# A change to a kernel

A Trainium2 kernel in Tile for eight cores. Each change is traced through the code before it is run; then its result is given, and at the end why.

## The inputs

From the reference program:

~~~python
D_MODEL = 2048
BATCH = 1
SEQ = 256
DEPTH = 1
GRID_W = 64
GM_GROUPS = 8
GM_HEAD = 128
GM_WIDTH = GM_GROUPS * GM_HEAD
CHUNK = 128
NA_HEADS = 16
NA_HEAD_DIM = 64
NA_WIDTH = NA_HEADS * NA_HEAD_DIM
NA_KR = 8
NA_KC = 16
N_BRANCH = 2
IN_COLS = 2 * GM_WIDTH + 3 * NA_WIDTH + N_BRANCH * D_MODEL
D_FF = 5504
CONV_W = 3
RMS_EPS = 1e-6
LN_EPS = 1e-5
NEG_INF = -1e30
kernel_name = "hybrid_gmlp_natten_convffn_encoder"
_drawn_inputs = setup_float32
def setup_float32(seed: int = 0) -> dict:
    key = jax.random.key(0)
    ks = jax.random.split(key, 17)
    f32 = jnp.float32
    n = lambda k, s: jax.random.normal(k, s, f32)
    return {
        "x": n(ks[0], (BATCH, SEQ, D_MODEL)),
        "norm_mix": 1.0 + 0.1 * n(ks[1], (DEPTH, D_MODEL)),
        "w_in": n(ks[2], (DEPTH, D_MODEL, IN_COLS)) * D_MODEL ** -0.5,
        "gm_ln_g": 1.0 + 0.1 * n(ks[3], (DEPTH, GM_WIDTH)),
        "gm_ln_b": 0.01 * n(ks[4], (DEPTH, GM_WIDTH)),
        "gm_w_s": n(ks[5], (DEPTH, GM_GROUPS, CHUNK, CHUNK)) * CHUNK ** -0.5,
        "gm_b_s": 1.0 + 0.1 * n(ks[6], (DEPTH, GM_GROUPS, CHUNK)),
        "na_rpb": 0.5 * n(ks[7], (DEPTH, NA_HEADS, 2 * NA_KR - 1, 2 * NA_KC - 1)),
        "w_branch": n(ks[8], (DEPTH, GM_WIDTH + NA_WIDTH, D_MODEL)) * GM_WIDTH ** -0.5,
        "w_out": n(ks[9], (DEPTH, D_MODEL, D_MODEL)) * D_MODEL ** -0.5,
        "norm_ffn": 1.0 + 0.1 * n(ks[10], (DEPTH, D_MODEL)),
        "w_up": n(ks[11], (DEPTH, D_MODEL, 2 * D_FF)) * D_MODEL ** -0.5,
        "conv_k": n(ks[12], (DEPTH, CONV_W, 2 * D_FF)) * CONV_W ** -0.5,
        "conv_b": 0.01 * n(ks[13], (DEPTH, 2 * D_FF)),
        "w_down": n(ks[14], (DEPTH, D_FF, D_MODEL)) * D_FF ** -0.5,
        "norm_final": 1.0 + 0.1 * n(ks[15], (D_MODEL,)),
    }
def setup_float32(seed=0):
    import zlib
    import numpy as np
    out = dict(_drawn_inputs(seed))
    spreads = {}
    factors = {'gm_ln_b': 8.0, 'conv_b': 8.0}
    for name, (base, spread) in spreads.items():
        noise = np.random.default_rng([zlib.crc32(name.encode()), seed]).standard_normal(out[name].shape)
        drawn = base * np.exp(spread * noise) if base else spread * noise
        out[name] = __import__('jax').numpy.asarray(drawn.astype(out[name].dtype))
    for name, factor in factors.items():
        out[name] = (out[name] * factor).astype(out[name].dtype)
    return out
def setup_inputs():
    return {k: jnp.asarray(v).astype(jnp.bfloat16) for k, v in setup_float32(0).items()}
~~~

## The kernel

This version passes the check below. Parts that the changes do not touch are left out, as marked.

~~~python
import numpy as np
from concourse import mybir, bass
BF = mybir.dt.bfloat16
F32 = mybir.dt.float32
ACT = mybir.ActivationFunctionType
ALU = mybir.AluOpType
AX = mybir.AxisListType
ALL = ("core_a", "core_b", "hbm")
GROUPS = [list(range(8))]
D = 2048
KT = 16
FF = 5504
FC = 688
NEG = -1e30
def input_shard_spec():
    return {
        "gm_ln_g": (None, ALL),
        "gm_ln_b": (None, ALL),
        "gm_w_s": (None, ALL, None, None),
        "gm_b_s": (None, ALL, None),
        "na_rpb": (None, ALL, None, None),
        "w_branch": (None, None, ALL),
        "w_out": (None, None, ALL),
        "norm_ffn": (None, ALL),
        "w_down": (None, None, ALL),
        "norm_final": (ALL,),
    }
def _constants():
    eye = np.eye(128, dtype=np.float32)
    rev = np.zeros((128, 128), dtype=np.float32)
    mask = np.zeros((128, 64), dtype=np.float32)
    for p in range(128):
        c = 63 - (p % 64)
        rev[p, (p // 64) * 64 + c] = 1.0
# ... lines 35 to 41 stand in the diff
    x = ins["x"][0]
    w_in = ins["w_in"][0]
    w_up = ins["w_up"][0]
    conv_k = ins["conv_k"][0]
    conv_b = ins["conv_b"]
    const_d = nc.inline_tensor(_constants().astype(mybir.dt.np(BF)))
    with tc.sbuf_pool(name="wts", bufs=1) as wts, \
            tc.sbuf_pool(name="per", bufs=1) as per, \
            tc.sbuf_pool(name="rot", bufs=2) as rot, \
            tc.psum_pool(name="ps", bufs=1) as ps, tc.manual_schedule():
        early_cm = tc.sbuf_pool(name="early", bufs=1)
        early = early_cm.__enter__()
        def big(shape, dt=F32, name="big"):
# ... lines 55 to 70 stand in the diff
        ident2 = per.tile([128, 128], BF, name="ident2")
        ones_f = per.tile([128, 128], F32, name="ones_f")
        ones_b = per.tile([128, 1], BF, name="ones_b")
        onesr = per.tile([1, 128], BF, name="onesr")
        neghalf = per.tile([128, 2], F32, name="neghalf")
        vecn = per.tile([19, 128], BF, name="vecn")
        vec = per.tile([128, 19], F32, name="vec")
        xn = early.tile([128, 2, D], BF, name="xn")
        xT = early.tile([128, KT, 256], BF, name="xT")
        xs = per.tile([128, 2, 256], BF, name="xs")
        bias = per.tile([128, 2, 6, 64], BF, name="bias")
        wsn = per.tile([128, 128], BF, name="wsn")
        wsT = per.tile([128, 128], BF, name="wsT")
        lnb = per.tile([128, 128], BF, name="lnb")
        bsr = per.tile([1, 128], BF, name="bsr")
        gfin = per.tile([128, 256], BF, name="gfin")
        ckn = per.tile([44, 128], BF, name="ckn")
        ck = per.tile([128, 44], F32, name="ck")
        st_all = per.tile([128, 8, 2, 6], F32, name="st_all")
        y_all = [per.tile([128, 8, 256], BF, name="y_all%d" % b) for b in range(2)]
        m_all = [per.tile([128, 8, 2, 128], BF, name="m_all%d" % a) for a in range(2)]
        h_all = [per.tile([128, 8, 2, 128], BF, name="h_all%d" % a) for a in range(2)]
        q_all = [per.tile([128, 8, 1], F32, name="q_all%d" % a) for a in range(2)]
        window = []
        stream = []
        small_loads = []
        held = []
        SYNC = mybir.DependencyInfo(mybir.DependencyClass.Sync, mybir.DependencyReason.DATA)
        def pump(n, depth=4):
            for _ in range(min(n, len(stream))):
                o_, i_ = stream.pop(0)
                ins_ = nc.sync.dma_start(out=o_, in_=i_).ins
                if len(window) >= depth:
                    tc.add_manual_dep(ins_, window[-depth].name, SYNC, reason="pace")
                while held:
                    tc.add_manual_dep(ins_, held.pop().name, SYNC, reason="behind the send")
                window.append(ins_)
                if small_loads:
                    o_, i_ = small_loads.pop(0)
                    nc.sync.dma_start(out=o_, in_=i_)
        nc.scalar.dma_start(out=vecn[0:16, :], in_=ins["norm_mix"][0].rearrange("(k p) -> k p", p=128))
        nc.scalar.dma_start(out=cst[:], in_=const_d[:])
        nc.scalar.dma_start(out=vecn[16:18, :], in_=ins["norm_ffn"][0].rearrange("(k p) -> k p", p=128))
        nc.scalar.dma_start(out=vecn[18:19, :], in_=ins["gm_ln_g"][:, :])
        for hf in range(2):
            for a in range(2):
                nc.sync.dma_start(out=xn[:, a, hf * 1024:(hf + 1) * 1024],
                                  in_=x[a * 128:(a + 1) * 128, hf * 1024:(hf + 1) * 1024])
        pid = nc.sync.partition_id()
        w_in_v = w_in.rearrange("(k p) f -> p k f", p=128)
        w_up_v = w_up.rearrange("(k p) f -> p k f", p=128)
        wbr_v = ins["w_branch"][0].rearrange("(b r p) f -> p b r f", p=128, r=8)
        wout_v = ins["w_out"][0].rearrange("(k p) f -> p k f", p=128)
        w_down = ins["w_down"][0]
        wd_r = w_down.rearrange("(r q) f -> r q f", r=8)
        def load_in(t, off, width):
            for i in range(0, KT, 4):
                stream.append((t[:, i:i + 4], w_in_v[:, i:i + 4, bass.ds(pid * width + off, width)]))
        def load_br(b):
# ... lines 130 to 140 stand in the diff
        stream.append((xs[:], x.rearrange("(a p) f -> p a f", p=128)[:, :, bass.ds(pid * 256, 256)]))
        for i in range(4):
            stream.append((wout[:, i * 4:(i + 1) * 4], wout_v[:, i * 4:(i + 1) * 4]))
        for w, off, n, nk in ((wu0, 0, 256, 4), (wu1, 256, 432, 2)):
# ... lines 145 to 156 stand in the diff
                        (lnb[:], ins["gm_ln_b"][0:1, :].broadcast_to([128, 128])),
                        (bsr[:], ins["gm_b_s"][0])]
# ... lines 159 to 179 stand in the diff
            for j in range(2):
                for a in range(2):
                    nc.tensor.transpose(tp[:, j, a * 128:(a + 1) * 128],
                                        xn[:, a, (k + j) * 128:(k + j + 1) * 128], identb)
            return tp
        def xevac(k, tp):
            if k % 4 == 0:
                nc.vector.tensor_tensor(xT[:, k:k + 2, :], tp[:],
                                        vec[:, k:k + 2].unsqueeze(2).broadcast_to([128, 2, 256]), ALU.mult)
            else:
                for j in range(2):
                    nc.scalar.activation(xT[:, k + j, :], tp[:, j], ACT.Copy, scale=vec[:, k + j:k + j + 1])
        vps = small([128, 16], BF, name="vps")
        nc.tensor.transpose(vps[:], vecn[0:16, :], identb[0:16, 0:16])
        nc.vector.tensor_copy(vec[:, 0:16], vps[:])
        for k in range(0, KT, 2):
            xevac(k, xpose(k))
        square(0)
        square(1)
        nc.vector.tensor_tensor(rs[:], ss[:, :, 0], ss[:, :, 1], ALU.add)
        nc.vector.tensor_scalar(rs[:], rs[:], 1.0 / D, 1e-6, ALU.mult, ALU.add)
        nc.gpsimd.tensor_tensor(rs[:], rs[:], neghalf[:], ALU.pow)
        nc.vector.tensor_scalar(ident2[:], cst[:, 0:128], 2.0, None, ALU.mult)
        def bcast_rows(dst, cols):
            diag = rot.tile([128, 2, 128], F32, name="diag")
            for a in range(2):
                nc.vector.tensor_scalar(diag[:, a], cst[:, 0:128], cols[:, a:a + 1], None, ALU.mult)
            bp = small([128, 256], name="bp")
            nc.tensor.matmul(bp[:], lhsT=ones_f[:], rhs=diag[:].rearrange("p a t -> p (a t)"), start=True, stop=True)
            nc.vector.tensor_copy(dst, bp[:])
# ... lines 210 to 223 stand in the diff
                    pump(after)
            return send
        with cc_ctx as cc:
            send = sender(cc)
            def nat(w):
                p = big([128, 2, 128], name="nat")
                for a in range(2):
                    for k in range(KT):
                        nc.tensor.matmul(p[:, a], lhsT=xT[:, k, a * 128:(a + 1) * 128], rhs=w[:, k],
                                         start=k == 0, stop=k == KT - 1)
                return p
            def tr(w, lo, hi):
                p = big([128, 256], name="tr")
                for k in range(KT):
                    nc.tensor.matmul(p[:hi - lo], lhsT=w[:, k, lo:hi], rhs=xT[:, k, :], start=k == 0, stop=k == KT - 1)
                return p
            vgp = nat(wp["vg"])
            vg = per.tile([128, 2, 128], F32, name="vg")
            st = per.tile([128, 2, 6], F32, name="st")
            for a in range(2):
                nc.scalar.activation(vg[:, a], vgp[:, a], ACT.Gelu_apprx_tanh, scale=rs[:, a:a + 1])
            for a in range(2):
                nc.vector.bn_stats(st[:, a], vg[:, a])
            send(st_all[:], st[:])
            th = per.tile([128, 2, 2, 2, 128], BF, name="th")
            def gate_out(gp, dst, rb):
# ... lines 250 to 295 stand in the diff
            gadd = per.tile([128, 128], F32, name="gadd")
            nc.vector.tensor_copy(gadd[:], addp[:])
# ... lines 298 to 343 stand in the diff
                        nc.tensor.matmul(gbp[a][:, m], lhsT=wg["gb"][:, k, m * 128:(m + 1) * 128],
                                         rhs=xT[:, k, a * 128:(a + 1) * 128], start=k == 0, stop=k == KT - 1)
            def gate_b_out(a):
                gt = rot.tile([128, 2, 128], F32, name="gt")
                nc.vector.tensor_tensor(gt[:], gbp[a][:],
                                        rbc[:, a * 128:(a + 1) * 128].unsqueeze(1).broadcast_to([128, 2, 128]),
                                        ALU.mult)
                nc.scalar.activation(th[:, a, 1], gt[:], ACT.Tanh, scale=0.5)
            gbp = [big([128, 2, 128], name="gbp") for a in range(2)]
            for g in range(2):
                off = g * FF
                small_loads.extend([
                    (ckn[g * 15:g * 15 + 15, :],
                     conv_k[:, bass.ds(pid * FC + off, 640)].rearrange("t (m c) -> t m c", c=128)),
                    (ckn[30:33, g * 64:g * 64 + 48], conv_k[:, bass.ds(pid * FC + off + 640, 48)]),
                    (ckn[33 + g * 5:38 + g * 5, :],
                     conv_b[0, bass.ds(pid * FC + off, 640)].rearrange("(m c) -> m c", c=128)),
                    (ckn[43:44, g * 64:g * 64 + 48], conv_b[:, bass.ds(pid * FC + off + 640, 48)])])
            small_loads.append((gfin[:], ins["norm_final"][:].unsqueeze(0).broadcast_to([128, 256])))
            def branch(a, b):
                bp = big([128, 2, 128], name="brp")
                for m in range(2):
                    for r in range(8):
                        nc.tensor.matmul(bp[:, m], lhsT=wbr[:, b, r, m * 128:(m + 1) * 128],
                                         rhs=y_all[b][:, r, a * 128:(a + 1) * 128], start=r == 0, stop=r == 7)
                mg = rot.tile([128, 2, 128], F32, name="mg%d" % b)
                nc.vector.scalar_tensor_tensor(mg[:].rearrange("p m t -> p (m t)"),
# ... lines 371 to 376 stand in the diff
                for h in range(2):
                    for kt in range(2):
                        nc.tensor.transpose(pt[:, h, kt], pe_[:, 2 * t + h, kt * 128:(kt + 1) * 128], identb)
                pT = rot.tile([128, 2, 2, 128], BF, name="pT")
                nc.vector.tensor_copy(pT[:], pt[:])
                pTs.append(pT)
            mga = [branch(0, 0)]
            for t in range(2):
                op = small([128, 128], name="op")
                for h in range(2):
                    hs = slice(h * 64, (h + 1) * 64)
                    for kt in range(2):
# ... lines 389 to 398 stand in the diff
                    gate_b(1, [0, 1])
                    gate_b_out(1)
                mgb = branch(a, 1)
                nc.vector.tensor_tensor(msend[a][:], mga[a][:], mgb[:], ALU.add)
# ... lines 403 to 408 stand in the diff
            hg = per.tile([128, 2], F32, name="hg")
            nc.vector.tensor_scalar(hg[:], vec[:, 16:18], 0.5, None, ALU.mult)
            r2 = per.tile([128, 256], F32, name="r2")
            def qsum(a):
                qps = small([128, 1], name="qps")
                for m in range(2):
                    nc.tensor.matmul(qps[:], lhsT=sqx[a][:, m], rhs=ones_b[:], start=m == 0, stop=m == 1)
                qs = rot.tile([128, 1], F32, name="qs")
                nc.vector.tensor_copy(qs[:], qps[:])
                send(q_all[a][:], qs[:], "R p f -> S p R f", after=(None, 100)[a])
            for a in range(2):
                ts_ = slice(a * 128, (a + 1) * 128)
                xp = big([128, 2, 128], name="xp")
                for m in range(2):
                    ms = slice(m * 128, (m + 1) * 128)
                    nc.tensor.matmul(xp[:, m], lhsT=xs[:, a, ms], rhs=ident2[:], start=True, stop=False)
                    for k in range(KT):
                        nc.tensor.matmul(xp[:, m], lhsT=wout[:, k, ms], rhs=m_all[a][:, k // 2, k % 2],
                                         start=False, stop=k == KT - 1)
                nc.scalar.activation(hsend[a][:, 0], xp[:, 0], ACT.Copy, scale=hg[:, 0:1])
                nc.vector.tensor_scalar(hsend[a][:, 1], xp[:, 1], hg[:, 1:2], None, ALU.mult)
                if a == 1:
                    qsum(0)
                send(h_all[a][:], hsend[a][:], after=(3, None)[a])
                nc.scalar.activation(sqx[a][:], xp[:], ACT.Square, scale=0.5)
                nc.vector.tensor_scalar(x2[:, :, ts_], xp[:], 0.5, None, ALU.mult)
            def up_mm(dst, w, a, ks=range(KT)):
                for k in ks:
                    nc.tensor.matmul(dst, lhsT=w(k), rhs=h_all[a][:, k // 2, k % 2], start=k == 0, stop=k == KT - 1)
            def wslice(j, g):
                w = (wu0, wu0, wu1, wu1, wu1)[j]
                lo = (0, 128, 0, 128, 256)[j]
                return lambda k: w[:, k, g, lo:lo + 128]
            pair_ps = {j: big([128, 2, 256], name="upp") for j in range(2)}
            def up_half(j, g, a):
                up_mm(pair_ps[j][:, g, a * 128:(a + 1) * 128], wslice(j, g), a)
            up_mm(pair_ps[0][:, 0, 0:128], wslice(0, 0), 0, range(0, 8))
            qsum(1)
            up_mm(pair_ps[0][:, 0, 0:128], wslice(0, 0), 0, range(8, KT))
# ... lines 448 to 459 stand in the diff
                            shared_outs=[t[:] for t in [*a_all, a_tail, *f_all, *r_all]], sems=12)
        send = sender(cc2.__enter__())
        def row_rstd(dst, src_all):
            tmp = rot.tile([128, 8], F32, name="tmp")
            nc.vector.tensor_scalar(tmp[:], src_all[:].rearrange("p r f -> p (r f)"), 1.0 / D, 1e-6 / 8, ALU.mult,
                                    ALU.add)
            nc.vector.tensor_reduce(dst, tmp[:], AX.X, ALU.add)
            nc.gpsimd.tensor_tensor(dst, dst, neghalf[:, 0:1], ALU.pow)
        ckp = small([128, 44], BF, name="ckp")
        nc.tensor.transpose(ckp[:], ckn[:], identb[0:44, 0:44])
        nc.vector.tensor_copy(ck[:], ckp[:])
        sbuf = [late.tile([128, 2, 258], F32, name="s%d" % i) for i in range(3)]
        for s in sbuf:
            nc.vector.memset(s[:, :, 0:1], 0.0)
            nc.vector.memset(s[:, :, 257:258], 0.0)
        def conv_mid(c, s, g, cols):
            nc.scalar.activation(c, s[:, g, 1:257], ACT.Identity, bias=ck[:, cols[3]:cols[3] + 1],
                                 scale=ck[:, cols[1]:cols[1] + 1])
        def conv_sides(c, s, g, cols):
            for i, lo in ((0, 0), (2, 2)):
                nc.vector.scalar_tensor_tensor(c, s[:, g, lo:lo + 256], ck[:, cols[i]:cols[i] + 1], c,
                                               ALU.mult, ALU.add)
        up_half(0, 1, 0)
        up_half(0, 1, 1)
        rr_ = per.tile([128, 2], F32, name="rr_")
        for a in range(2):
            row_rstd(rr_[:, a:a + 1], q_all[a])
        bcast_rows(r2[:], rr_)
        up_half(1, 1, 0)
        up_half(1, 1, 1)
        def cols(j, g):
            return [g * 15 + j, g * 15 + 5 + j, g * 15 + 10 + j, 33 + g * 5 + j]
        def start_pair(j):
            s = sbuf[j % 3]
            nc.vector.tensor_tensor(s[:, :, 1:257], pair_ps[j][:], r2[:].unsqueeze(1).broadcast_to([128, 2, 256]),
                                    ALU.mult)
            c = lrot.tile([128, 2, 256], F32, name="c")
            for g in range(2):
                conv_mid(c[:, g], s, g, cols(j, g))
            return c
        def finish_pair(j, c):
            for g in range(2):
                conv_sides(c[:, g], sbuf[j % 3], g, cols(j, g))
            tt = lrot.tile([128, 256], F32, name="tt")
            nc.scalar.activation(tt[:], c[:, 0], ACT.Silu)
            asend = lrot.tile([128, 256], BF, name="asend")
            nc.gpsimd.tensor_tensor(asend[:], tt[:], c[:, 1], ALU.mult)
            send(a_all[j][:], asend[:], "R p f -> S p R f")
        c0 = start_pair(0)
        c1 = start_pair(1)
        finish_pair(0, c0)
        finish_pair(1, c1)
        for j in range(2, 5):
            pair_ps[j] = big([128, 2, 256], name="upp")
        for j in range(2, 5):
            up_half(j, 0, 0)
            up_half(j, 0, 1)
        for j in range(2, 5):
            up_half(j, 1, 0)
            up_half(j, 1, 1)
        for g in range(2):
            nc.vector.tensor_copy(wmx[:, :, g * 64:g * 64 + 48], wu1[:, :, g, 384:432])
        mp_ = big([128, 256], name="mixp")
        for a in range(2):
            up_mm(mp_[:, a * 128:(a + 1) * 128], lambda k: wmx[:, k], a)
        c2 = start_pair(2)
        c3 = start_pair(3)
        finish_pair(2, c2)
        c4 = start_pair(4)
        finish_pair(3, c3)
        s = sbuf[2]
        nc.vector.tensor_tensor(s[:, 0, 1:257], mp_[:], r2[:], ALU.mult)
        cm = lrot.tile([128, 2, 256], F32, name="c")
        mcols = [30, 31, 32, 43]
        conv_mid(cm[:, 0], s, 0, mcols)
        finish_pair(4, c4)
        conv_sides(cm[:, 0], s, 0, mcols)
        cv = lrot.tile([48, 256], F32, name="cv")
        nc.scalar.copy(cv[:], cm[64:112, 0])
        ttm = lrot.tile([128, 256], F32, name="tt")
        nc.scalar.activation(ttm[0:48], cm[0:48, 0], ACT.Silu)
        tsend = per.tile([48, 256], BF, name="tsend")
        nc.vector.tensor_tensor(tsend[:], ttm[0:48], cv[:], ALU.mult)
        for i in range(3):
            send(a_tail[:, i], tsend[i * 16:(i + 1) * 16, :], "R p f -> S (R p) f")
        dps = [big([128, 256], name="dp") for a in range(2)]
        def dn_mm(a, r, j):
            nc.tensor.matmul(dps[a][:], lhsT=a_all[j][:, r, a * 128:(a + 1) * 128], rhs=wdm[:, r, j], start=False,
                             stop=False, skip_group_check=True)
        def dn(a, js):
            ts_ = slice(a * 128, (a + 1) * 128)
            for j in js:
                if j == "res":
                    for m in range(2):
                        nc.tensor.matmul(dps[a][:, m * 128:(m + 1) * 128], lhsT=x2[:, m, ts_], rhs=identb,
                                         start=m == 0, stop=False, skip_group_check=True)
                elif j == "tail":
                    for i in range(3):
                        nc.tensor.matmul(dps[a][:], lhsT=a_tail[:, i, ts_], rhs=wdt[:, i], start=False,
                                         stop=i == 2, skip_group_check=True)
# ... lines 560 to 563 left out
        fss = [rot.tile([128, 1], F32, name="fss") for a in range(2)]
        def dn_out(a):
            fq = lrot.tile([128, 256], BF, name="fq")
            nc.scalar.activation(fq[:], dps[a][:], ACT.Square, accum_out=fss[a][:])
            nc.vector.tensor_tensor(fs[a][:], dps[a][:], gfin[:], ALU.mult)
            send(r_all[a][:], fss[a][:], "R p f -> S p R f")
            send(f_all[a][:], fs[a][:], "R p f -> S p R f", after=0)
        outs_ = [lrot.tile([128, 8, 256], BF, name="o") for a in range(2)]
        def dn_store_scale(a):
            rf = rot.tile([128, 1], F32, name="rf")
            row_rstd(rf[:], r_all[a])
            nc.vector.tensor_scalar(outs_[a][:, 0:5], f_all[a][:, 0:5], rf[:, 0:1], None, ALU.mult)
            nc.scalar.activation(outs_[a][:, 5:8], f_all[a][:, 5:8], ACT.Copy, scale=rf[:, 0:1])
        def dn_store(a):
            for lo, hi in ((0, 5), (5, 8)):
# ... lines 579 to 581 left out
                if a == 0:
                    tc.add_manual_dep(d.ins, held[-1].name, SYNC, reason="behind the last send")
# ... lines 584 to 599 left out
        late_cm.__exit__(None, None, None)
~~~

## The check

Each version is built for the chip and then run in the instruction-level simulator with its race detector on. The run must end, and the outputs must be finite and agree with the reference within bounds. A version can fail by a data race, a semaphore race, a deadlock, NaN or inf, wrong values, a read of memory that it has not written, or a refusal by the build. The simulator fills memory that was never written with NaN and refuses most reads of bytes that still belong to an earlier tile. Tile gives a tile its slot at its first write; tiles of one tag take their slots in the order in which the code first writes them, while other ready work may be reordered; a deadlock over slots is found when the kernel is built. The race detector takes semaphore waits and drains, with what follows from them, as order. Queue order serves between TensorE's matmuls and transposes, except in the row-tile case below; on another engine it does not order a compute instruction's write after an earlier compute instruction's read, whatever the distance. It also counts as data races, when nothing orders them, two engines on one PSUM bank and 32-partition quadrant, reads included; two matmuls from different row tiles of one tiling mode into one bank and quadrant; and two Pool instructions in which different Q7 cores both read or both write the same 16 partitions, the cores being counted from each operand's start partition. A wait on an engine's compute instruction covers its earlier compute instructions. Most reads of SBUF or PSUM bytes last written under another tensor's name are refused, padding included.

## Change 1, to the kernel above

~~~diff
--- before.py
+++ after.py
@@ -35,7 +35,9 @@
         lo = min(max(c - 8, 0), 48)
         mask[p, :] = NEG
         mask[p, lo:lo + 16] = 0.0
-    return np.concatenate([eye, rev, mask], axis=1)
+    scale = np.ones((128, 8), dtype=np.float32)
+    scale[:, 2:4] = 0.125
+    return np.concatenate([eye, rev, mask, scale], axis=1)
 def kernel(tc, ins, outs):
     nc = tc.nc
     out = outs[0][0]
@@ -55,16 +57,17 @@
             return ps.tile(shape, dt, name=name, tag="big", bufs=6)
         def small(shape, dt=F32, name="sm"):
             return ps.tile(shape, dt, name=name, tag="small", bufs=2)
-        wp = {n: early.tile([128, KT, 128], BF, name="w_" + n) for n in ("vg", "q", "k", "va", "u")}
+        wp = {n: early.tile([128, KT, 128], BF, name="w_" + n) for n in ("vg",)}
+        w4 = early.tile([128, KT, 512], BF, name="w_4")
+        asnd = early.tile([128, 8, 256], BF, name="asnd")
+        arcv = per.tile([128, 8, 256], BF, name="arcv")
         wg = {n: early.tile([128, KT, 256], BF, name="w_" + n) for n in ("ga", "gb")}
         wbr = wts.tile([128, 2, 8, 256], BF, name="wbr")
         wout = wts.tile([128, KT, 256], BF, name="wout")
         wu0 = wts.tile([128, KT, 2, 256], BF, name="wu0")
         wu1 = wts.tile([128, KT, 2, 432], BF, name="wu1")
         wmx = wts.tile([128, KT, 128], BF, name="wmx")
-        wdm = wts.tile([128, 8, 5, 256], BF, name="wdm")
-        wdt = wts.tile([128, 3, 256], BF, name="wdt")
-        cst = per.tile([128, 320], BF, name="cst")
+        cst = per.tile([128, 328], BF, name="cst")
         identb = cst[:, 0:128]
         revb = cst[:, 128:256]
         toep = per.tile([128, 2, 258], BF, name="toep")
@@ -130,11 +133,9 @@
             for i in range(2):
                 stream.append((wbr[:, b, i * 4:(i + 1) * 4], wbr_v[:, b, i * 4:(i + 1) * 4]))
         load_in(wp["vg"], 1024, 128)
+        for i in range(0, KT, 2):
+            stream.append((w4[:, i:i + 2], w_in_v[:, i:i + 2, bass.ds(pid * 512 + ((pid + 6) >> 3) * 1024, 512)]))
         load_in(wg["ga"], 5120, 256)
-        load_in(wp["u"], 0, 128)
-        load_in(wp["q"], 2048, 128)
-        load_in(wp["k"], 3072, 128)
-        load_in(wp["va"], 4096, 128)
         load_br(0)
         load_in(wg["gb"], 7168, 256)
         load_br(1)
@@ -145,12 +146,9 @@
             for g in range(2):
                 for i in range(0, KT, nk):
                     stream.append((w[:, i:i + nk, g], w_up_v[:, i:i + nk, bass.ds(pid * FC + g * FF + off, n)]))
-        for r in range(8):
-            stream.append((wdm[:, r], w_down[r * FC:r * FC + 640, :].rearrange("(j p) f -> p j f", p=128)))
-        for i in range(3):
-            stream.append((wdt[:, i], wd_r[:, 640 + i * 16:656 + i * 16, :]))
         tick = per.tile([1, 8], F32, name="tick")
         nc.gpsimd.memset(ckn[:], 0.0)
+        nc.gpsimd.memset(asnd[:], 0.0)
         nc.gpsimd.memset(wmx[:], 0.0)
         pump(6)
         small_loads += [(wsn[:], ins["gm_w_s"][0, 0]),
@@ -159,21 +157,24 @@
         for rr in range(2):
             src = bass.AP(ins["na_rpb"], (5 - rr) * 31 - 48, [[1, 64], [465, 2], [1, 258]])
             small_loads.append((toep[rr * 64:rr * 64 + 64], src))
-        pump(24)
+        pump(13)
+        pv = nc.vector.partition_id()
+        pa = nc.scalar.partition_id()
+        pp = nc.tensor.partition_id()
         dummy = per.tile([128, 1], F32, name="dummy")
         nc.vector.memset(neghalf[:], -0.5)
         nc.scalar.activation(dummy[:], neghalf[:, 0:1], ACT.Gelu_apprx_tanh)
         nc.vector.memset(ones_f[:], 1.0)
         nc.vector.memset(ones_b[:], 1.0)
         nc.vector.memset(onesr[:], 1.0)
-        sq = early.tile([128, 2, 1024], BF, name="sq")
-        sq2 = early.tile([128, 2, 1024], BF, name="sq2")
+        sq = early.tile([128, 1024], BF, name="sq")
+        sq2 = early.tile([128, 1024], BF, name="sq2")
         ss = per.tile([128, 2, 2], F32, name="ss")
         rs = per.tile([128, 2], F32, name="rs")
         def square(hf):
             xh = slice(hf * 1024, (hf + 1) * 1024)
-            nc.scalar.activation(sq[:, hf], xn[:, 0, xh], ACT.Square, accum_out=ss[:, 0, hf:hf + 1])
-            nc.vector.scalar_tensor_tensor(sq2[:, hf], xn[:, 1, xh], 1.0, xn[:, 1, xh], ALU.mult, ALU.mult,
+            nc.scalar.activation(sq[:], xn[:, 0, xh], ACT.Square, accum_out=ss[:, 0, hf:hf + 1])
+            nc.vector.scalar_tensor_tensor(sq2[:], xn[:, 1, xh], 1.0, xn[:, 1, xh], ALU.mult, ALU.mult,
                                            accum_out=ss[:, 1, hf:hf + 1])
         def xpose(k):
             tp = big([128, 2, 256], BF, name="tp")
@@ -210,14 +211,14 @@
         rbc = per.tile([128, 256], F32, name="rbc")
         cc_ctx = tc.collective(
             replica_groups=GROUPS,
-            shared_outs=[t[:] for t in [st_all, *y_all, *m_all, *h_all, *q_all]],
-            sems=9)
+            shared_outs=[t[:] for t in [arcv, st_all, *y_all, *m_all, *h_all, *q_all]],
+            sems=10)
         def sender(cc):
             nsem = [0]
-            def send(dst, src, pattern="R p a f -> S p R a f", after=None):
+            def send(dst, src, pattern="R p a f -> S p R a f", after=None, form="repeat"):
                 s = cc.sems[nsem[0]]
                 nsem[0] += 1
-                n = cc.remote_dma_broadcast_einops(dst, src, remote_sem=s, repeat=pattern)
+                n = cc.remote_dma_broadcast_einops(dst, src, remote_sem=s, **{form: pattern})
                 cc.wait_inc(s, n, acquire=[dst])
                 if after is not None:
                     held.append(nc.gpsimd.memset(tick[:, len(window) % 8:len(window) % 8 + 1], 0.0).ins)
@@ -250,46 +251,50 @@
                 gt = rot.tile([128, 256], F32, name="gt")
                 nc.vector.tensor_tensor(gt[:], gp, rb, ALU.mult)
                 nc.scalar.activation(dst, gt[:].rearrange("p (a t) -> p a t", a=2), ACT.Tanh, scale=0.5)
-            gps = [tr(wg["ga"], m * 128, (m + 1) * 128) for m in range(2)]
-            bcast_rows(rbc[:], rs)
-            for m in range(2):
-                gate_out(gps[m][:], th[:, :, 0, m, :], rbc[:])
-            up_ = tr(wp["u"], 0, 128)
-            ut = per.tile([128, 256], F32, name="ut")
-            nc.vector.tensor_tensor(ut[:], up_[:], rbc[:], ALU.mult)
-            uT = per.tile([128, 256], F32, name="uT")
-            nc.scalar.activation(uT[:], ut[:], ACT.Gelu_apprx_tanh)
-            qT = per.tile([128, 256], BF, name="qT")
-            kT = per.tile([128, 256], BF, name="kT")
-            qp = tr(wp["q"], 0, 128)
-            vps2 = small([128, 19], BF, name="vps")
-            nc.tensor.transpose(vps2[:], vecn[:], identb[0:19, 0:19])
-            wsp = small([128, 128], BF, name="wsp")
-            nc.tensor.transpose(wsp[:], wsn[:], identb)
-            mv = per.tile([128, 2, 2], F32, name="mv")
-            lr = per.tile([128, 2], F32, name="lr")
-            sta = per.tile([128, 2, 8, 6], F32, name="sta")
-            nc.vector.tensor_copy(sta[:], st_all[:].rearrange("p r a s -> p a r s"))
-            for a in range(2):
-                nc.vector.bn_aggr(mv[:, a], sta[:, a].rearrange("p r s -> p (r s)"))
-            nc.vector.tensor_scalar(lr[:], mv[:, :, 1], 1e-5, None, ALU.add)
-            nc.gpsimd.tensor_tensor(lr[:], lr[:], neghalf[:], ALU.pow)
-            nc.vector.tensor_copy(vec[:, 16:19], vps2[:, 16:19])
-            nc.vector.tensor_copy(wsT[:], wsp[:])
-            nc.vector.scalar_tensor_tensor(qT[:], qp[:], 0.125, rbc[:], ALU.mult, ALU.mult)
-            kp = big([128, 256], name="tr")
-            def k_mm(ks):
-                for k in ks:
-                    nc.tensor.matmul(kp[:], lhsT=wp["k"][:, k], rhs=xT[:, k, :], start=k == 0, stop=k == KT - 1)
             def warm(n):
                 wp_ = small([128, 256], name="warm")
                 for _ in range(n):
                     nc.tensor.matmul(wp_[:], lhsT=identb, rhs=xT[:, 0, :], start=True, stop=True)
-            k_mm(range(0, 8))
+            rbs = early.tile([128, 256], F32, name="rbs")
+            fps = [big([128, 256], name="four") for t in range(4)]
+            def four(ts, ks):
+                for k in ks:
+                    for t in ts:
+                        nc.tensor.matmul(fps[t][:], lhsT=w4[:, k, t * 128:(t + 1) * 128], rhs=xT[:, k, :],
+                                         start=k == 0, stop=k == KT - 1)
+            four(range(4), range(0, 6))
+            bcast_rows(rbc[:], rs)
+            nc.vector.tensor_tensor(rbs[:], rbc[:], cst[:, bass.ds(pv + 320, 1)].broadcast_to([128, 256]), ALU.mult)
+            four(range(4), range(6, 12))
+            vps2 = small([128, 19], BF, name="vps")
+            nc.tensor.transpose(vps2[:], vecn[:], identb[0:19, 0:19])
+            nc.vector.tensor_copy(vec[:, 16:19], vps2[:, 16:19])
+            wsp = small([128, 128], BF, name="wsp")
+            nc.tensor.transpose(wsp[:], wsn[:], identb)
+            nc.vector.tensor_copy(wsT[:], wsp[:])
+            mv = per.tile([128, 2, 2], F32, name="mv")
+            lr = per.tile([128, 2], F32, name="lr")
+            sta = early.tile([128, 2, 8, 6], F32, name="sta")
+            nc.vector.tensor_copy(sta[:], st_all[:].rearrange("p r a s -> p a r s"))
+            for a in range(2):
+                nc.vector.bn_aggr(mv[:, a], sta[:, a].rearrange("p r s -> p (r s)"))
+            nc.vector.tensor_scalar(lr[:], mv[:, :, 1], 1e-5, None, ALU.add)
+            nc.gpsimd.tensor_tensor(lr[:], lr[:], neghalf[:], ALU.pow)
             vn = per.tile([128, 2, 128], BF, name="vn")
-            ysend = [per.tile([128, 256], BF, name="ysend%d" % b) for b in range(2)]
             for a in range(2):
                 nc.vector.tensor_scalar(vn[:, a], vg[:, a], mv[:, a, 0:1], lr[:, a:a + 1], ALU.subtract, ALU.mult)
+            for h in range(2):
+                win = toep[:, h]
+                win = bass.AP(win.tensor, win.offset, [win.ap[0], [31, 6], [1, 64]])
+                nc.gpsimd.tensor_tensor(bias[:, h], win, cst[:, 256:320].unsqueeze(1).broadcast_to([128, 6, 64]),
+                                        ALU.add)
+            for t in range(4):
+                four([t], range(12, KT))
+                nc.vector.tensor_tensor(asnd[:, bass.ds((pv & 1) * 4 + t, 1), :].squeeze(1), fps[t][:], rbs[:],
+                                        ALU.mult)
+            send(arcv[:], asnd[:], "R p S f -> S p R f", form="rearrange", after=7)
+            gps = [tr(wg["ga"], 0, 128)]
+            gate_out(gps[0][:], th[:, :, 0, 0, :], rbc[:])
             addp = small([128, 128], name="addp")
             nc.tensor.matmul(addp[:], lhsT=lnb[:], rhs=wsT[:], start=True, stop=False)
             nc.tensor.matmul(addp[:], lhsT=onesr[:], rhs=bsr[:], start=False, stop=True)
@@ -298,46 +303,54 @@
             mps = small([128, 2, 128], name="mp")
             for a in range(2):
                 nc.tensor.matmul(mps[:, a], lhsT=vn[:, a], rhs=wsT[:], start=True, stop=True)
+            mt = early.tile([128, 2, 128], F32, name="mt")
+            for a in range(2):
+                nc.vector.scalar_tensor_tensor(mt[:, a], mps[:, a], vec[:, 18:19], gadd[:], ALU.mult, ALU.add)
+            gps.append(tr(wg["ga"], 128, 256))
+            gate_out(gps[1][:], th[:, :, 0, 1, :], rbc[:])
+            sps = [big([128, 2, 256], name="sp") for h in range(2)]
             for h in range(2):
-                win = toep[:, h]
-                win = bass.AP(win.tensor, win.offset, [win.ap[0], [31, 6], [1, 64]])
-                nc.gpsimd.tensor_tensor(bias[:, h], win, cst[:, 256:320].unsqueeze(1).broadcast_to([128, 6, 64]),
-                                        ALU.add)
-            k_mm(range(8, 16))
-            nc.vector.tensor_tensor(kT[:], kp[:], rbc[:], ALU.mult)
-            warm(4)
-            nmx = per.tile([128, 4], F32, name="nmx")
+                for t in range(2):
+                    nc.tensor.matmul(sps[h][:, t], lhsT=revb,
+                                     rhs=bias[:, h, 2 - 2 * t:6 - 2 * t].rearrange("p j c -> p (j c)"),
+                                     start=t == 0, stop=False, skip_group_check=True)
+            def slot(p, n):
+                return bass.ds(((p >> 2) & 1) + 2 * n, 1)
+            nmx = per.tile([128, 2, 2], F32, name="nmx")
             den = per.tile([128, 4], F32, name="den")
             rden = per.tile([128, 4], F32, name="rden")
-            pe_ = per.tile([128, 4, 256], BF, name="pe_")
-            sps = []
-            for t in range(2):
-                for h in range(2):
-                    hs = slice(h * 64, (h + 1) * 64)
-                    sp = big([128, 256], name="sp")
-                    nc.tensor.matmul(sp[:], lhsT=revb,
-                                     rhs=bias[:, h, 2 - 2 * t:6 - 2 * t].rearrange("p j c -> p (j c)"),
-                                     start=True, stop=True)
-                    nc.tensor.matmul(sp[:], lhsT=qT[hs, t * 128:(t + 1) * 128], rhs=kT[hs, :],
-                                     start=False, stop=True, skip_group_check=True)
-                    sps.append(sp)
-            for i in range(4):
-                nc.vector.tensor_reduce(nmx[:, i:i + 1], sps[i][:], AX.X, ALU.max, negate=True)
-                nc.scalar.activation(pe_[:, i], sps[i][:], ACT.Exp, bias=nmx[:, i:i + 1],
-                                     accum_out=den[:, i:i + 1])
-            for a in range(2):
-                mt = rot.tile([128, 128], F32, name="mt")
-                nc.vector.scalar_tensor_tensor(mt[:], mps[:, a], vec[:, 18:19], gadd[:], ALU.mult, ALU.add)
-                nc.vector.tensor_tensor(ysend[0][:, a * 128:(a + 1) * 128], mt[:], uT[:, a * 128:(a + 1) * 128],
-                                        ALU.mult)
-            send(y_all[0][:], ysend[0][:], "R p f -> S p R f")
-            for i in range(4):
+            pe_ = early.tile([128, 4, 256], BF, name="pe_")
+            qkv = early.tile([128, 2, 256], BF, name="qkv")
+            for i, n in ((0, 1), (1, 2)):
+                nc.vector.tensor_copy(qkv[:, i], arcv[:, slot(pv, n), :].squeeze(1))
+            vaT = early.tile([128, 256], BF, name="vaT")
+            nc.scalar.copy(vaT[:], arcv[:, slot(pa, 3), :].squeeze(1))
+            for h in range(2):
+                hs = slice(h * 64, (h + 1) * 64)
+                for t in range(2):
+                    nc.tensor.matmul(sps[h][:, t], lhsT=qkv[hs, 0, t * 128:(t + 1) * 128], rhs=qkv[hs, 1],
+                                     start=False, stop=t == 1, skip_group_check=True)
+            vap = small([128, 2, 128], BF, name="vap")
+            for a in range(2):
+                nc.tensor.transpose(vap[:, a], vaT[:, a * 128:(a + 1) * 128], identb)
+            uT = early.tile([128, 2, 128], F32, name="uT")
+            nc.scalar.activation(uT[:].rearrange("p a t -> p (a t)"), arcv[:, slot(pa, 0), :].squeeze(1),
+                                 ACT.Gelu_apprx_tanh)
+            ysend = [per.tile([128, 256], BF, name="ysend%d" % b) for b in range(2)]
+            va = per.tile([128, 2, 128], BF, name="va")
+            for h in range(2):
+                nc.vector.tensor_reduce(nmx[:, h], sps[h][:], AX.X, ALU.max, negate=True)
+                for t in range(2):
+                    i = 2 * t + h
+                    nc.scalar.activation(pe_[:, i], sps[h][:, t], ACT.Exp, bias=nmx[:, h, t:t + 1],
+                                         accum_out=den[:, i:i + 1])
+            nc.vector.tensor_tensor(ysend[0][:], mt[:].rearrange("p a t -> p (a t)"),
+                                    uT[:].rearrange("p a t -> p (a t)"), ALU.mult)
+            send(y_all[0][:], ysend[0][:], "R p f -> S p R f", after=2)
+            nc.vector.tensor_copy(va[:], vap[:])
+            for i in (0, 2, 1, 3):
                 nc.vector.reciprocal(rden[:, i:i + 1], den[:, i:i + 1])
                 nc.vector.tensor_scalar(pe_[:, i], pe_[:, i], rden[:, i:i + 1], None, ALU.mult)
-            vap = nat(wp["va"])
-            va = per.tile([128, 2, 128], BF, name="va")
-            for a in range(2):
-                nc.vector.tensor_scalar(va[:, a], vap[:, a], rs[:, a:a + 1], None, ALU.mult)
             def gate_b(a, ms):
                 for m in ms:
                     for k in range(KT):
@@ -371,6 +384,8 @@
                                                th[:, a, b].rearrange("p m t -> p (m t)"), 1.0,
                                                bp[:].rearrange("p m t -> p (m t)"), ALU.add, ALU.mult)
                 return mg
+            gate_b(0, [0, 1])
+            gate_b_out(0)
             pTs = []
             for t in range(2):
                 pt = small([128, 2, 2, 128], BF, name="pt")
@@ -389,10 +404,8 @@
                         nc.tensor.matmul(op[hs, :], lhsT=va[:, kt, hs], rhs=pTs[t][:, h, kt],
                                          start=kt == 0, stop=kt == 1)
                 nc.scalar.copy(ysend[1][:, t * 128:(t + 1) * 128], op[:])
-            send(y_all[1][:], ysend[1][:], "R p f -> S p R f", after=6)
+            send(y_all[1][:], ysend[1][:], "R p f -> S p R f", after=3)
             mga.append(branch(1, 0))
-            gate_b(0, [0, 1])
-            gate_b_out(0)
             msend = [per.tile([128, 2, 128], BF, name="msend%d" % a) for a in range(2)]
             for a in range(2):
                 if a == 1:
@@ -403,6 +416,18 @@
                 send(m_all[a][:], msend[a][:], after=(2, 1)[a])
             nc.scalar.activation(dummy[:], neghalf[:, 0:1], ACT.Silu)
             early_cm.__exit__(None, None, None)
+            late_cm = tc.sbuf_pool(name="late", bufs=1, reuse_waits="tile")
+            late = late_cm.__enter__()
+            a_all = [late.tile([128, 8, 256], BF, name="a_all%d" % j) for j in range(5)]
+            a_tail = late.tile([128, 3, 256], BF, name="a_tail")
+            f_all = [late.tile([128, 8, 256], BF, name="f_all%d" % a) for a in range(2)]
+            r_all = [late.tile([128, 8, 1], F32, name="r_all%d" % a) for a in range(2)]
+            wdm = late.tile([128, 8, 5, 256], BF, name="wdm")
+            wdt = late.tile([128, 3, 256], BF, name="wdt")
+            for r in range(8):
+                stream.append((wdm[:, r], w_down[r * FC:r * FC + 640, :].rearrange("(j p) f -> p j f", p=128)))
+            for i in range(3):
+                stream.append((wdt[:, i], wd_r[:, 640 + i * 16:656 + i * 16, :]))
             hsend = [per.tile([128, 2, 128], BF, name="hsend%d" % a) for a in range(2)]
             sqx = [per.tile([128, 2, 128], BF, name="sqx%d" % a) for a in range(2)]
             x2 = per.tile([128, 2, 256], BF, name="x2")
@@ -448,12 +473,6 @@
             up_half(1, 0, 0)
             up_half(0, 0, 1)
             up_half(1, 0, 1)
-        late_cm = tc.sbuf_pool(name="late", bufs=1, reuse_waits="tile")
-        late = late_cm.__enter__()
-        a_all = [late.tile([128, 8, 256], BF, name="a_all%d" % j) for j in range(5)]
-        a_tail = late.tile([128, 3, 256], BF, name="a_tail")
-        f_all = [late.tile([128, 8, 256], BF, name="f_all%d" % a) for a in range(2)]
-        r_all = [late.tile([128, 8, 1], F32, name="r_all%d" % a) for a in range(2)]
         lrot_cm = tc.sbuf_pool(name="lrot", bufs=2, reuse_waits="tile")
         lrot = lrot_cm.__enter__()
         cc2 = tc.collective(replica_groups=GROUPS,
~~~

### Trace

1. The hunks in order:
- `_constants` gains `scale` [128,8]. `cst` grows to 328 columns.
- The weights `q`, `k`, `va`, `u` become `w4` [128,16,512]. `asnd` (early) and `arcv` (per) are new. `wdm` and `wdt` leave `wts`.
- The stream gets eight `w4` loads, drops the four weights and defers `wdm`/`wdt`. `asnd` is memset.
- `pump(24)` becomes `pump(13)`. `pv`, `pa`, `pp` appear. `sq`/`sq2` are halved.
- `arcv` joins `shared_outs`, `sems=10`, and `send` gets `form`.
- The projections are rewritten with `fps` (tag big), an exchange, `slot`, two-half `sps`, and `vap` by transpose.
- `gate_b(0)` moves before the transposes. `after` values change.
- `late` opens inside `cc`, with `wdm`/`wdt` in it.

2. Constants: 128+128+64+8 = 328, equal to `cst`. `cst[:, bass.ds(pv + 320, 1)]` reads columns 320 to 327. `scale[:, 2:4] = 0.125` hits cores 2 and 3, and 0.125 is exact in bf16. Closed.

3. Which columns does `w4` take? The offset is `pid*512 + ((pid+6)>>3)*1024`. Core 0: 0. Core 1: 7>>3 = 0, so 512. Core 2: 1024+1024 = 2048, the start of q. Core 3: 2560. Core 4: 3072 (k). Core 5: 3584. Core 6: 4096 (va). Core 7: 3584+1024 = 4608, ending at 5120. The old offsets were 0, 2048, 3072 and 4096. So cores 2n and 2n+1 hold kind n, and cores 2 and 3 carry q, matching the 0.125.

4. Does the exchange route them? Core R computes group (R&1)*4+t and writes `asnd[:, bass.ds((pv & 1) * 4 + t, 1), :]`. Core 5, t=2 writes slot 6, which is k for core 6. The pattern `R p S f -> S p R f` puts sender R's slot S into `arcv[:, R]` of core S. The reader uses `((p >> 2) & 1) + 2 * n`: core 6, n=2 gives 1+4 = 5. Core 0 reads 0, 2, 4, 6; core 7 reads 1, 3, 5, 7. They agree. Indices stay in 0..7. The unused slots of `asnd` are zero from `nc.gpsimd.memset(asnd[:], 0.0)`, so the send reads no unwritten byte, and the memset covers the whole tile before the Vector writes, under the same name.

5. Scaling: `rbs` is `rbc` times the core's factor, and `asnd` is `fps[t]*rbs`, token along the free dimension. u then goes through Gelu at the receiver, q has rs and 0.125, k has rs, va has rs per token. The old code applied the same factors. The extra bf16 rounding of u is small beside the bf16 already used. `vaT` is [feature, token]; two transposes give [token, feature], the shape `op` wants as `lhsT=va[:, kt, hs]`.

6. Semaphores: sends in `cc` are st, arcv, y0, y1, m0, m1, h0, q0, h1, q1, ten, equal to `sems=10`, one semaphore each. `arcv` is written only by the exchange and read behind `acquire=[dst]`. No increment can be mistaken for another's.

7. PSUM of `fps`: four tiles of tag big, 1 KiB each, one bank each. `start=k == 0` occurs once per bank, then calls over 0..5, 6..11, 12..15 continue. The Vector read of `fps[t]` follows `four([t], range(12, KT))`, and PE's next work is in another bank. `nat`'s tile plus four is five of six slots, and `vg` frees its one. No cycle appears.

8. `sps[h]` is [128,2,256] F32 = 2 KiB, a whole bank. For t=0 `start=True` clears the bank's bits; t=1 has `start=False`. Does t=1 add to stale data? The Trainium skill's PSUM page says a first_mm clears the bits over the bank and a later matmul without it overwrites where clear, so t=1 overwrites. Bits are then set for both halves and the q·k products add. `stop` is set only at t=1; the same page says last_mm has no observable effect, and `skip_group_check=True` stands on all. Row tiles: in the q·k products h=0 uses partitions 0-63 into `sps[0]`, h=1 uses 64-127 into `sps[1]`, so two row tiles of one tiling mode never share a bank. Closed.

9. Softmax: `nmx[:, h]` takes the maxima of both t, then Exp reads `sps[h][:, t]` with `nmx[:, h, t:t+1]`. Vector reads bank 0 before ScalarE through that dependency; Vector's next reduce is in bank 1. Index `i = 2*t+h` matches `pe_[:, 2 * t + h]` in the transposes. `den` is written for all four before the reciprocals over (0, 2, 1, 3).

10. Tag small, two slots: bp, vps2, wsp, addp, mps, vap, pt, pt, op, op. Each reader sits on Vector or ScalarE before the second-next first write: `gadd` frees addp before vap, the `mt` operations free mps before pt, `va` frees vap before the second pt. Tag big onward: gps0, gps1, sps0, sps1, gbp0, brp; readers precede in queue order. `gate_b(0)` needs `wg["gb"]`, checked next. No deadlock over slots.

11. Pumping. Stream indices: vg 0-3, w4 4-11, ga 12-15, br0 16-17, gb 18-21, br1 22-23, xs 24, wout 25-28, wu0 29-36, wu1 37-52, then wdm/wdt 53-63. 6+13 = 19 issued covers w4, ga and br0. `after=7` gives 26: gb complete before `gate_b(0)`. y0: 28. y1: 31, wout complete. m: 33, 34. h0: 37, all of wu0 before the first `up_mm`. `qsum(1)` with 100 issues the rest, wdm included, which was appended earlier. Small loads: five ride on the 13; the later nine ride on 3+2+1+3 = 9, before the transpose of `ckn`. The held memset behind the arcv send waits only for `asnd`, whose weights are all issued by 12. No cycle.

12. Memory. Early: vg 4096, w4 16384, asnd 4096, ga and gb 16384, xn 8192, xT 8192, sq and sq2 4096, others about 7040: about 68.5 KB. Late with its rotating pool is about 77 KB, with `wdm` 20480 in it; `wts` is down to 64512; per about 49.6 KB, rot about 10.5 KB. About 201.5 KB, below the roughly 208 KiB (212992 bytes) of the Trainium skill's SBUF page, and smaller than the version before.

13. Is `wdm` written over live early tiles? It overlaps space such as `gb` and `xn`. Its loads are appended and issued after `early_cm.__exit__`, with `reuse_waits="tile"`; the last readers, such as `gate_b(1, [0, 1])`, precede in code and wait for nothing on these loads. `asnd` as a send source is an accessor of its tile, so its release covers the read. `a_all` still enters service through `cc2`. No cycle and no stale name.

14. Smaller points. `sq[:]` rewritten on one engine is a tracked write after write. The `gt` shapes are equal in bytes. `mt`, `uT`, `qkv`, `vaT`, `pe_` are each written before reading and last read before early closes. No GpSimd instruction touches PSUM. The register-offset operands are in SBUF, start at partition 0 and are element aligned. `pp` is unused. How the builder takes `form="rearrange"` and `&` on a register is not printed.

15. Forecast: no fault is found. The riskiest new access is the read of `arcv` through `slot`, closed by `((p >> 2) & 1) + 2 * n` matching the sender's `(pv & 1) * 4 + t`, behind `cc.wait_inc(s, n, acquire=[dst])`. The residual doubt is the builder's handling of the new send form and of early space under a remote send. A pass is expected.

Verdict before the run: it passes the check (chance of passing: 76 in 100).

### Result

The version passed the check.

## Why change 1 passed

A near version read memory that it had not written, or went out of bounds:

~~~text
concourse.bass_interp.WorkerFailure: Worker process crashed during simulation: 1 (exit code 1), 2 (exit code 1), 3 (exit code 1), 4 (exit code 1), 5 (exit code 1), 6 (exit code 1), 7 (exit code 1), 8 (exit code 1)
Worker 1 raised RuntimeError: Attempt to read data for sbuf tensor asnd_114 (id: 8) accessed memory that's uninitialized
(The other workers' errors are in this exception's `raised`, and on stderr.)
~~~

From that version to this one:

~~~diff
--- before.py
+++ after.py
@@ -149,4 +149,5 @@
         tick = per.tile([1, 8], F32, name="tick")
         nc.gpsimd.memset(ckn[:], 0.0)
+        nc.gpsimd.memset(asnd[:], 0.0)
         nc.gpsimd.memset(wmx[:], 0.0)
         pump(6)
~~~

The exchange was most likely to break in its source. `asnd` has eight slots of 256, but each core computes only four: with `bass.ds((pv & 1) * 4 + t, 1)` and t from 0 to 3, an even core writes slots 0 to 3 and an odd core slots 4 to 7. `send(arcv[:], asnd[:], "R p S f -> S p R f", form="rearrange", after=7)` pushes every slot, because slot S is destined for core S. Half the source would be unwritten without `nc.gpsimd.memset(asnd[:], 0.0)`, which writes the whole tile before the Vector writes.

The near version lacks exactly that line. Its message says that reading `asnd_114` "accessed memory that's uninitialized", and workers 1 to 8 crashed. The message does not name the reading instruction. It is likely the send, the only printed reader of `asnd`. The deciding rule, that unwritten memory may as a rule not be read, comes from the check and the message.

The zeros change no result. A core takes four of the eight sender rows in `arcv`, through `slot`: core 6 reads 1, 3, 5 and 7, and those odd senders computed slots 4 to 7, slot 6 among them. Cores 0 to 3 read the even senders, which computed slots 0 to 3, so no core reads a row that holds only zeros.

On a chip. No chip run of this version is shown, and a pass in the simulator leaves that open.

The trace in hindsight. The forecast was right. Step 4 decided it: it traced both halves of the exchange and named the memset that writes the unused slots.

Step 11 is false in "waits only for `asnd`": on the same Pool queue, earlier in the code, stand the `lr` power, which depends on `st_all` from all cores, and the `bias` adds, which depend on `toep`. Those loads are issued by the first 19 pumps, so no cycle follows.

Step 12's total for late with its rotating pool rests partly on left-out lines. Step 14 left open how the builder takes the `rearrange` form and `&` on a register; the pass settles both for this build.

To carry over. When a change sends a whole tile of which each core computes only some slots, check that something writes the remaining slots first, and that each receiver reads only the rows of senders that filled its slot.
